# A change to a kernel

A Trainium2 kernel in Tile. Each change is traced through the code before it is run; then its result is given, and at the end why.

## The inputs

From the reference program:

~~~python
D_MODEL = 2048
BATCH = 1
SEQ = 256
DEPTH = 1
GRID_W = 64
HEAD_DIM = 128
NA_HEADS = 8
NA_WIDTH = NA_HEADS * HEAD_DIM
NA_WIN_ROWS = 8
NA_WIN_COLS = 16
DIFF_HEADS = 4
DIFF_QK_DIM = HEAD_DIM
DIFF_V_DIM = 2 * HEAD_DIM
DIFF_QK_WIDTH = DIFF_HEADS * 2 * DIFF_QK_DIM
DIFF_WIDTH = DIFF_HEADS * DIFF_V_DIM
MIX_WIDTH = NA_WIDTH + DIFF_WIDTH
IN_WIDTH = 3 * NA_WIDTH + 2 * DIFF_QK_WIDTH + DIFF_WIDTH
D_FF = -(-8 * D_MODEL // (3 * 256)) * 256
REL_BUCKETS = 32
REL_MAX_DIST = 128
Q_BLOCK = 128
LN_EPS = 1e-5
DEEPNORM_ALPHA = (2.0 * DEPTH) ** 0.25
DEEPNORM_BETA = (8.0 * DEPTH) ** -0.25
kernel_name = "hybrid_natten_diffattn_deepnorm_encoder"
_drawn_inputs = setup_inputs
def setup_inputs(seed: int = 0) -> dict:
    key = jax.random.key(seed)
    ks = jax.random.split(key, 20)
    f32 = jnp.float32
    beta = DEEPNORM_BETA
    col_scale = np.ones((IN_WIDTH,), dtype=np.float32)
    col_scale[2 * NA_WIDTH:3 * NA_WIDTH] = beta
    col_scale[IN_WIDTH - DIFF_WIDTH:] = beta
    w_in = jax.random.normal(ks[1], (DEPTH, D_MODEL, IN_WIDTH), f32) * (D_MODEL ** -0.5) * jnp.asarray(col_scale)
    return {
        'x': jax.random.normal(ks[0], (BATCH, SEQ, D_MODEL), f32),
        'ln_in_g': 1.0 + 0.02 * jax.random.normal(ks[2], (D_MODEL,), f32),
        'ln_in_b': 0.02 * jax.random.normal(ks[3], (D_MODEL,), f32),
        'w_in': w_in,
        'na_rpb': 0.1 * jax.random.normal(ks[4], (DEPTH, NA_HEADS, 2 * NA_WIN_ROWS - 1, 2 * NA_WIN_COLS - 1), f32),
        'lambda_q1': 0.1 * jax.random.normal(ks[5], (DEPTH, DIFF_QK_DIM), f32),
        'lambda_k1': 0.1 * jax.random.normal(ks[6], (DEPTH, DIFF_QK_DIM), f32),
        'lambda_q2': 0.1 * jax.random.normal(ks[7], (DEPTH, DIFF_QK_DIM), f32),
        'lambda_k2': 0.1 * jax.random.normal(ks[8], (DEPTH, DIFF_QK_DIM), f32),
        'diff_subln_g': 1.0 + 0.02 * jax.random.normal(ks[9], (DEPTH, DIFF_V_DIM), f32),
        'rel_bias_table': 0.1 * jax.random.normal(ks[10], (REL_BUCKETS, DIFF_HEADS), f32),
        'w_out': jax.random.normal(ks[11], (DEPTH, MIX_WIDTH, D_MODEL), f32) * (MIX_WIDTH ** -0.5) * beta,
        'ln1_g': 1.0 + 0.02 * jax.random.normal(ks[12], (DEPTH, D_MODEL), f32),
        'ln1_b': 0.02 * jax.random.normal(ks[13], (DEPTH, D_MODEL), f32),
        'w_gate': jax.random.normal(ks[14], (DEPTH, D_MODEL, D_FF), f32) * (D_MODEL ** -0.5) * beta,
        'w_up': jax.random.normal(ks[15], (DEPTH, D_MODEL, D_FF), f32) * (D_MODEL ** -0.5) * beta,
        'w_down': jax.random.normal(ks[16], (DEPTH, D_FF, D_MODEL), f32) * (D_FF ** -0.5) * beta,
        'ln2_g': 1.0 + 0.02 * jax.random.normal(ks[17], (DEPTH, D_MODEL), f32),
        'ln2_b': 0.02 * jax.random.normal(ks[18], (DEPTH, D_MODEL), f32),
    }
def setup_inputs(seed=0):
    import zlib
    import numpy as np
    out = dict(_drawn_inputs(seed))
    spreads = {}
    factors = {'na_rpb': 32.744,
     'lambda_k2': 7.165,
     'diff_subln_g': 22.679,
     'ln1_g': 7.96,
     'ln1_b': 7.7,
     'ln2_g': 7.858,
     'ln2_b': 8.027}
    for name, (base, spread) in spreads.items():
        noise = np.random.default_rng([zlib.crc32(name.encode()), seed]).standard_normal(out[name].shape)
        drawn = base * np.exp(spread * noise) if base else spread * noise
        out[name] = __import__('jax').numpy.asarray(drawn.astype(out[name].dtype))
    for name, factor in factors.items():
        out[name] = (out[name] * factor).astype(out[name].dtype)
    return out
~~~

## The kernel

This version passes the check below. Lines that stand in the diff are not repeated here, as marked.

~~~python
from contextlib import ExitStack
import numpy as np
import concourse.bass as bass
import concourse.tile as tile
from concourse import mybir
from concourse._compat import with_exitstack
F32 = mybir.dt.float32
F32R = mybir.dt.float32r
AF = mybir.ActivationFunctionType
ALU = mybir.AluOpType
AX = mybir.AxisListType
P = 128
S = 256
D = 2048
KT = D // P
DFF = 5632
NFC = DFF // 512
KF = DFF // P
NA_H = 8
DF_H = 4
GW = 64
ALPHA = 2.0 ** 0.25
EPS = 1e-5
# ... lines 24 to 60 stand in the diff
    tmp = ctx.enter_context(tc.tile_pool(name="tmp", bufs=2))
    slab = ctx.enter_context(tc.tile_pool(name="slab", bufs=46))
    dram = ctx.enter_context(tc.tile_pool(name="dram", bufs=1, space=bass.MemoryType.DRAM))
    ps_acc = ctx.enter_context(tc.tile_pool(name="ps_acc", bufs=6, space=bass.MemoryType.PSUM))
    ps_side = ctx.enter_context(tc.tile_pool(name="ps_side", bufs=2, space=bass.MemoryType.PSUM))
    uid = [0]
    def nm(s):
        uid[0] += 1
# ... lines 69 to 76 stand in the diff
    def load_x(t):
        for c in range(4):
            nc.sync.dma_start(chunk(h[t], c), A["x"][0, t * P : (t + 1) * P, c * 512 : (c + 1) * 512])
    def bcast_vec(ap):
        ts = [slot([P, 1024]) for _ in range(2)]
        for i in range(2):
            nc.gpsimd.dma_start(ts[i], ap[:, i * 1024 : (i + 1) * 1024].to_broadcast([P, 1024]))
        return ts
    units = []
    def add_group(name, ks, srcs, lhs):
        for i, k in enumerate(ks):
            units.append(dict(group=name, k=k, first=i == 0, last=i == len(ks) - 1, srcs=srcs, lhs=lhs))
    W_IN = A["w_in"][0]
    W_OUT = A["w_out"][0]
    W_G = A["w_gate"][0]
    W_U = A["w_up"][0]
    W_D = A["w_down"][0]
    hT, mixT, h1T, mid = {}, {}, {}, {}
    for name, off in (("dq", 3072), ("dk", 4096), ("dv", 5120), ("nq", 0), ("nk", 1024), ("nv", 2048)):
        add_group(name, range(KT), [W_IN[:, off : off + 1024]], hT)
    for n in range(2):
        add_group(("o", n), list(range(8, 16)) + list(range(8)), [W_OUT[:, n * 1024 : (n + 1) * 1024]], mixT)
    for c in range(NFC):
        add_group(("f", c), range(KT), [W_G[:, c * 512 : (c + 1) * 512], W_U[:, c * 512 : (c + 1) * 512]], h1T)
    for n in range(2):
        add_group(("d", n), range(KF), [W_D[:, n * 1024 : (n + 1) * 1024]], mid)
    U = len(units)
    raw, wh, wl = {}, {}, {}
    def load(u):
        if u >= U:
            return
        r = slot([P, 1024])
        raw[u] = r
        k, srcs = units[u]["k"], units[u]["srcs"]
        w = 1024 // len(srcs)
        for i, src in enumerate(srcs):
            nc.sync.dma_start(r[:, i * w : (i + 1) * w], src[k * P : (k + 1) * P, :])
    def split_hi(u):
        wh[u] = slot([P, 1024], F32R)
# ... lines 116 to 123 stand in the diff
            split_lo(u)
    acc = {}
# ... lines 126 to 132 stand in the diff
        xl = xl[:, t * P : (t + 1) * P]
        st, sp = un["first"], un["last"]
        hi, lo = wh[u], wl[u]
        nc.tensor.matmul(a0, xh, hi[:, :512], start=st, stop=False)
        nc.tensor.matmul(a1, xh, hi[:, 512:], start=st, stop=False)
        nc.tensor.matmul(a0, xh, lo[:, :512], start=False, stop=False)
        nc.tensor.matmul(a1, xh, lo[:, 512:], start=False, stop=False)
        nc.tensor.matmul(a0, xl, hi[:, :512], start=False, stop=sp)
        nc.tensor.matmul(a1, xl, hi[:, 512:], start=False, stop=sp)
# ... lines 142 to 159 stand in the diff
            stats[key] = small.tile([P, 4, 6], F32, tag="stats", name=nm("stats"))
        nc.vector.bn_stats(stats[key][:, c, :], src)
    def rsqrt(dst, src, mul, post=None):
        nc.gpsimd.tensor_scalar(dst, src, mul, EPS, op0=ALU.mult, op1=ALU.add)
        w = dst.shape[1]
        nc.gpsimd.tensor_tensor(dst, dst, mhalf if w == 1 else mhalf.to_broadcast([P, w]), op=ALU.pow)
        if post is not None:
            nc.gpsimd.tensor_scalar(dst, dst, post, 0.0, op0=ALU.mult, op1=ALU.add)
    def ln_end(key):
        mv[key] = small.tile([P, 2], F32, tag="mv", name=nm("mv"))
        nc.vector.bn_aggr(mv[key], stats[key])
        rstd[key] = small.tile([P, 1], F32, tag="rstd", name=nm("rstd"))
        rsqrt(rstd[key], mv[key][:, 1:2], 1.0)
    def ln_scale(key, y, g):
        nc.vector.scalar_tensor_tensor(y, y, mv[key][:, 0:1], g, op0=ALU.subtract, op1=ALU.mult)
    def ln_shift(key, y, b):
        nc.vector.scalar_tensor_tensor(y, y, rstd[key], b, op0=ALU.mult, op1=ALU.add)
    def new_T(store, tiles, j):
        hi = slot([P, 4, S], F32R)
        lo = slot([P, 4, S], F32R)
        tiles[j] = (hi, lo)
        for i in range(4):
            store[4 * j + i] = (hi[:, i, :], lo[:, i, :])
    def pe_transpose4(nat):
        bk = bank()
# ... lines 185 to 191 stand in the diff
        bv = bk.rearrange("p (a b) -> p a b", b=P)
        hs, ls = hi[:, :, t * P : (t + 1) * P], lo[:, :, t * P : (t + 1) * P]
# ... lines 194 to 222 stand in the diff
    ident = const.tile([P, P], F32, name="ident")
    nc.scalar.dma_start(ident, A["c_ident"])
    load_x(0)
    load(0)
    load(1)
    load_x(1)
    for u in range(2, NPRE):
        load(u)
    mhalf = const.tile([P, 1], F32, name="mhalf")
    nc.gpsimd.memset(mhalf, -0.5)
# ... lines 233 to 240 stand in the diff
    g_in = [slot([P, 1024]) for _ in range(2)]
# ... lines 242 to 248 stand in the diff
    def spread_end(i):
        nc.scalar.copy(chunk(g_in if i < 4 else b_in, i % 4), rows.pop(i))
    ln_chunk(("in", 0), 0, chunk(h[0], 0))
    nc.vector.tensor_tensor(gbl, gbrow, gbh.bitcast(F32), op=ALU.subtract)
    for c in range(1, 4):
        ln_chunk(("in", 0), c, chunk(h[0], c))
    ln_end(("in", 0))
    for c in range(3):
        spread(c)
        spread(4 + c)
    for i in (0, 4, 1, 5, 2, 6):
# ... lines 260 to 287 stand in the diff
    nlam = const.tile([P, 1], F32, name="nlam")
    t5 = []
    def setup():
        onehot = slot([32, 512])
        nc.gpsimd.dma_start(onehot, A["c_onehot"])
        nc.gpsimd.dma_start(rel, A["rel_bias_table"])
        lv = slot([P, 4, P])
        for i, n in enumerate(("lambda_q1", "lambda_k1", "lambda_q2", "lambda_k2")):
            nc.gpsimd.dma_start(lv[:, i, :], A[n].to_broadcast([P, P]))
# ... lines 297 to 310 stand in the diff
                t5[qt],
                bass.AP(tensor=diag_d.tensor, offset=diag_d.offset + qt * P, ap=[[1, P], [512, DF_H], [1, S]]),
            )
        lp = small.tile([P, 2, P], F32, tag="lp", name="lp", bufs=1)
# ... lines 315 to 340 stand in the diff
            nc.vector.tensor_tensor_reduce(
                out=s[:, i, :],
                in0=bk[:, i * S : (i + 1) * S],
                in1=bias[i],
                scale=1.0,
                scalar=-3.0e38,
                op0=ALU.add,
                op1=ALU.max,
# ... lines 349 to 358 stand in the diff
        for kt in range(2):
            for qt in range(2):
                nc.tensor.transpose(
                    out=bk[:, kt * S + qt * P : kt * S + (qt + 1) * P],
# ... lines 363 to 370 stand in the diff
            yield None
        free[what] -= n
    def diff_head(hd):
        while have.get("dq", 0) < 4 or have.get("dk", 0) < 4 or "setup" not in have:
            yield None
# ... lines 376 to 416 stand in the diff
        rs = small.tile([P, 2], F32, tag="rs", name=nm("rs"))
# ... lines 418 to 424 stand in the diff
                nc.tensor.transpose(
                    out=bk[:, half * S + qt * P : half * S + (qt + 1) * P],
                    in_=o[:, qt, half * P : (half + 1) * P],
                    identity=ident,
                )
        j = 2 + hd // 2
        if j not in mixT_tiles:
            new_T(mixT, mixT_tiles, j)
        hi, lo = mixT_tiles[j]
        for half in range(2):
            i = 2 * (hd % 2) + half
            src = bk[:, half * S : (half + 1) * S]
            nc.scalar.activation(hi[:, i, :], src, AF.Copy, scale=subg[:, half : half + 1])
            nc.vector.scalar_tensor_tensor(
                lo[:, i, :], src, subg[:, half : half + 1], hi[:, i, :].bitcast(F32), op0=ALU.mult, op1=ALU.subtract
# ... lines 440 to 451 stand in the diff
                    offset=rpb.offset + hd * 15 * 31 + (7 - qr) * 31 - 48,
                    ap=[[1, GW], [31, 4], [1, GW]],
                ),
            )
# ... lines 456 to 465 stand in the diff
                nb[:, qt, :].rearrange("p (a b) -> p a b", b=GW)[:, :, ::-1],
                cap.rearrange("p (a b) -> p a b", b=GW),
# ... lines 468 to 500 stand in the diff
            new_T(mixT, mixT_tiles, j)
        hi, lo = mixT_tiles[j]
# ... lines 503 to 519 stand in the diff
        if name in ("dq", "dk", "nq", "nk"):
            nat = slot([P, 1024])
# ... lines 522 to 539 stand in the diff
            for i in range(2):
                y = chunk(h[t], 2 * n + i)
                nc.vector.scalar_tensor_tensor(y, y, ALPHA, a[i], op0=ALU.mult, op1=ALU.add)
                ln_chunk(("1", t), 2 * n + i, y)
            if n == 0 and t == 1:
                ln1["g"] = bcast_vec(A["ln1_g"])
# ... lines 546 to 562 stand in the diff
                ln2["g"] = bcast_vec(A["ln2_g"])
                ln2["b"] = bcast_vec(A["ln2_b"])
# ... lines 565 to 571 stand in the diff
        ln_chunk(("2", t), c, y)
# ... lines 573 to 610 stand in the diff
            f = u < NF0 or FFN <= u < FFN + NF1
            yield 0, u, f
# ... lines 613 to 623 stand in the diff
                yield 1, t1, False
                t1 += 1
    def last_steps():
        us = range(U - L2, U)
# ... lines 628 to 633 stand in the diff
                xh, xl = (x[:, P:] for x in mid[units[u]["k"]])
                nc.tensor.matmul(a, xh, wh[u][:, sl], start=False, stop=False)
# ... lines 636 to 657 stand in the diff
def _constants():
    limits = [8, 12, 16, 23, 32, 46, 64, 91]
    onehot = np.zeros((32, 512), np.float32)
    for i in range(511):
        r = i - 255
        n = abs(r)
        b = n if n < 8 else 7 + sum(n >= x for x in limits)
        onehot[b + (16 if r > 0 else 0), 510 - i] = 1.0
    q = np.arange(128)[:, None] % GW
    k = np.arange(256)[None, :] % GW
    start = np.clip(q - 8, 0, GW - 16)
    cap = np.where((k >= start) & (k < start + 16), np.float32(3e38), np.float32(MASKED)).astype(np.float32)
    return {"c_onehot": onehot, "c_cap": cap, "c_ident": np.eye(128, dtype=np.float32)}
def kernel(**inputs):
    import concourse.bacc as _bacc
    import concourse.tile as _tile
    from concourse import mybir as _mybir
    from concourse.bass_utils import run_bass_kernel_spmd as _run
    nc = _bacc.Bacc("TRN2", target_bir_lowering=False, num_devices=1)
    arrays, args = {}, {}
    given = {name: np.ascontiguousarray(inputs[name]) for name in _INS}
    given["na_rpb"] = np.ascontiguousarray(inputs["na_rpb"][..., ::-1])
    given.update(_constants())
    for name, a in given.items():
        if a.ndim == 1:
            a = a.reshape(1, -1)
        arrays[f"in_{name}_dram"] = a
        args[name] = nc.dram_tensor(f"in_{name}_dram", a.shape, _mybir.dt.from_np(a.dtype), kind="ExternalInput").ap()
    out = nc.dram_tensor("out_0_dram", (1, S, D), F32, kind="ExternalOutput").ap()
    with _tile.TileContext(nc) as tc:
        layer_kernel(tc, args, out)
    r = _run(nc, [arrays], core_ids=[0])
    return r.results[0]["out_0_dram"]
~~~

## The check

Each version is built for the chip and then run in the instruction-level simulator with its race detector on. The run must end, and the outputs must be finite and agree with the reference within bounds. A version can fail by a data race, a semaphore race, a deadlock, NaN or inf, wrong values, a read of memory that it has not written, or a refusal by the build. The simulator fills memory that was never written with NaN and refuses most reads of bytes that still belong to an earlier tile. Tile gives a tile its slot at its first write; tiles of one tag take their slots in the order in which the code first writes them, while other ready work may be reordered; a deadlock over slots is found when the kernel is built.

## Change 1, to the kernel above

~~~diff
--- before.py
+++ after.py
@@ -24,37 +24,141 @@
 LAM_INIT = 0.8 - 0.6 * 1.0
 QSCALE = 128.0 ** -0.5
 MASKED = -1e30
+ALL = slice(None)
+SLACK = 1.6
+BACKLOG = 3.0
+SPARE = 1.5
+URGENT = 3
+class Engine:
+    def __init__(self, timed, engine, name):
+        self.timed, self.engine, self.name = timed, engine, name
+    def __getattr__(self, op):
+        def call(*args, **kw):
+            result = getattr(self.engine, op)(*args, **kw)
+            outs, ins = [], []
+            for i, (key, x) in enumerate([("", x) for x in args] + list(kw.items())):
+                if hasattr(x, "tensor") and hasattr(x, "ap"):
+                    (outs if key in ("out", "accum_out") or (i == 0 and not key) else ins).append(x)
+            self.timed.note(self.name, op, outs, ins)
+            return result
+        return call
+class Timed:
+    LATENCY = dict(pe=0.2, act=0.15, dve=0.13, pool=0.1, dma=1.2)
+    def __init__(self, nc):
+        self.nc = nc
+        self.clock = dict(pe=0.0, act=0.0, dve=0.0, pool=0.0, dma=0.7)
+        self.cells = {}
+        self.tensor = Engine(self, nc.tensor, "pe")
+        self.scalar = Engine(self, nc.scalar, "act")
+        self.vector = Engine(self, nc.vector, "dve")
+        self.gpsimd = Engine(self, nc.gpsimd, "pool")
+        self.sync = Engine(self, nc.sync, "sp")
+    def __getattr__(self, name):
+        return getattr(self.nc, name)
+    def times(self, ap):
+        name, dims = ap.tensor.name, list(ap.ap)
+        if name not in self.cells:
+            self.cells[name] = (np.zeros(64), np.zeros(64))
+        at = np.array([ap.offset % dims[0][0] if dims[0][0] > 0 else 0])
+        for step, num in dims[1:]:
+            at = np.add.outer(at, np.arange(num) * step).ravel()
+        return (*self.cells[name], np.unique(at // 64 % 64))
+    def ready(self, *aps):
+        return max([float(w[c].max()) for w, _, c in map(self.times, aps)], default=0.0)
+    def idle(self, *aps):
+        return max([float(max(w.max(), r.max())) for w, r, _ in map(self.times, aps)], default=0.0)
+    def note(self, name, op, outs, ins):
+        n = max(int(np.prod([c for _, c in list(x.ap)[1:]])) for x in outs + ins)
+        start = self.ready(*ins)
+        for w, r, c in map(self.times, outs):
+            start = max(start, float(r[c].max()), float(w[c].max()) if name != "pe" and op != "dma_start" else 0.0)
+        if op == "dma_start":
+            dims = [c for _, c in list(outs[0].ap)]
+            rows = np.prod(dims[:-1])
+            if name in self.clock:
+                start = self.clock[name] = max(self.clock[name], start) + (1.05 if name == "pool" else 0.1)
+            end = max(self.clock["dma"], start) + float(max(rows * dims[-1] * 4 / 360e3, rows * 0.0026))
+            if name == "pool":
+                end += 2.0
+            name = "dma"
+        else:
+            first = str(ins[0].dtype) if ins else ""
+            wide = any(bass.MemoryType.PSUM in str(getattr(x.tensor, "_space", "")) for x in ins)
+            m = int(np.prod([c for _, c in list(outs[0].ap)[1:]]))
+            if name == "pe":
+                cost = 0.107 if op == "transpose" else m / 2400 * (4 if first.endswith("float32") else 1) + 0.003
+            elif name == "act":
+                cost = 0.1 + n / 1200
+            elif name == "dve":
+                fast = op in ("tensor_scalar", "tensor_copy") and not wide
+                cost = 0.07 + n / (1920 if fast else 960)
+            else:
+                cost = 0.1 + n / 400
+            end = max(self.clock[name], start) + cost
+        self.clock[name] = end
+        for w, r, c in map(self.times, ins):
+            r[c] = np.maximum(r[c], end)
+        for w, r, c in map(self.times, outs):
+            w[c] = end + self.LATENCY[name]
+    def follows(self, tile, last):
+        self.times(tile)[1][:] = self.idle(last)
 class Side:
-    def __init__(self):
-        self.now = 0
+    def __init__(self, nc, banks):
+        self.nc, self.banks = nc, banks
         self.tasks = []
-    def add(self, gen, wait=1, first=False):
-        self.tasks.insert(0 if first else len(self.tasks), [self.now + abs(wait), wait > 0, gen])
-    def run(self):
-        self.now += 1
-        left = {True: 1, False: 2}
+    def add(self, gen, first=False):
+        task = [None, gen]
+        self.tasks.insert(0 if first else len(self.tasks), task)
+    def advance(self, task):
+        try:
+            task[0] = next(task[1])
+        except StopIteration:
+            self.tasks.remove(task)
+    def look(self):
         for task in list(self.tasks):
-            when, kind, gen = task
-            if when > self.now or not left[kind]:
-                continue
-            try:
-                wait = next(gen)
-            except StopIteration:
-                self.tasks.remove(task)
-                left[kind] -= 1
-                continue
-            if wait is not None:
-                left[kind] -= 1
-                task[0], task[1] = self.now + abs(wait), wait > 0
+            if task[0] is None:
+                self.advance(task)
+    def at(self, task):
+        engine, aps = task[0]
+        when = self.nc.ready(*aps)
+        return max(when, self.nc.idle(*self.banks[-2:-1])) if engine == "pe" else when
+    def elementwise(self, now, backlog):
+        for _ in range(4):
+            self.look()
+            done = False
+            for task in list(self.tasks):
+                if task[0] is None or task[0][0] == "pe":
+                    continue
+                clock = self.nc.clock[task[0][0]]
+                if clock < now + backlog and self.at(task) <= max(clock, now):
+                    self.advance(task)
+                    done = True
+            if not done:
+                return
+    def best(self):
+        self.look()
+        stages = [(self.at(t), i) for i, t in enumerate(self.tasks) if t[0] is not None and t[0][0] == "pe"]
+        if not stages:
+            return None, 1e9
+        now = self.nc.clock["pe"]
+        for when, i in stages:
+            if when + SLACK <= now:
+                return self.tasks[i], when
+        when, i = min(stages)
+        return self.tasks[i], when
     def drain_until(self, cond):
-        for _ in range(10000):
+        for _ in range(1000):
+            self.look()
             if cond():
                 return
-            self.run()
+            for task in list(self.tasks):
+                if task[0] is not None:
+                    self.advance(task)
+                    break
         raise RuntimeError("side work does not end")
 @with_exitstack
 def layer_kernel(ctx: ExitStack, tc: tile.TileContext, A: dict, out: bass.AP):
-    nc = tc.nc
+    nc = Timed(tc.nc)
     ctx.enter_context(tc.manual_schedule())
     const = ctx.enter_context(tc.tile_pool(name="const", bufs=1))
     small = ctx.enter_context(tc.tile_pool(name="small", bufs=4))
@@ -69,8 +173,24 @@
         return f"{s}_{uid[0]}"
     def slot(shape, dt=F32):
         return slab.tile(shape, dt, tag="slab", name=nm("sl"))
+    rings = {}
+    def ring(tag, bufs, shape=(P, 2, S), dt=F32):
+        tiles = rings.setdefault(tag, [])
+        tiles.append(tmp.tile(list(shape), dt, tag=tag, name=nm(tag), bufs=bufs))
+        if len(tiles) > bufs:
+            nc.follows(tiles[-1], tiles[-1 - bufs])
+        return tiles[-1]
+    banks, accs = [], []
     def bank():
-        return ps_side.tile([P, 512], F32, tag="side", name=nm("bk"))
+        banks.append(ps_side.tile([P, 512], F32, tag="side", name=nm("bk")))
+        if len(banks) > 2:
+            nc.follows(banks[-1], banks[-3])
+        return banks[-1]
+    def acc_bank():
+        accs.append(ps_acc.tile([P, 512], F32, tag="acc", name=nm("acc")))
+        if len(accs) > 6:
+            nc.follows(accs[-1], accs[-7])
+        return accs[-1]
     h = [[slot([P, 1024]) for _ in range(2)] for _ in range(2)]
     def chunk(ts, c):
         return ts[c // 2][:, (c % 2) * 512 : (c % 2) * 512 + 512]
@@ -116,8 +236,7 @@
         nc.scalar.activation(wh[u], raw[u], AF.Copy)
     def split_lo(u):
         wl[u] = slot([P, 1024], F32R)
-        engine = nc.gpsimd if on_pool(u) else nc.vector
-        engine.tensor_tensor(wl[u], raw[u], wh[u].bitcast(F32), op=ALU.subtract)
+        nc.vector.tensor_tensor(wl[u], raw[u], wh[u].bitcast(F32), op=ALU.subtract)
     def split(u):
         if u not in wh:
             split_hi(u)
@@ -126,7 +245,7 @@
     def mm_step(t, u):
         un = units[u]
         if un["first"]:
-            acc[t] = [ps_acc.tile([P, 512], F32, tag="acc", name=nm("acc")) for _ in range(2)]
+            acc[t] = [acc_bank() for _ in range(2)]
         a0, a1 = acc[t]
         xh, xl = un["lhs"][un["k"]]
         xh = xh[:, t * P : (t + 1) * P]
@@ -142,18 +261,21 @@
     def mm_step32(t, u, lhs):
         un = units[u]
         if un["first"]:
-            acc[t] = [ps_acc.tile([P, 512], F32, tag="acc", name=nm("acc")) for _ in range(2)]
+            acc[t] = [acc_bank() for _ in range(2)]
         for i, a in enumerate(acc[t]):
             nc.tensor.matmul(
                 a, lhs[un["k"]], raw[u][:, i * 512 : (i + 1) * 512], start=un["first"], stop=un["last"]
             )
     FFN = 8 * KT
-    POOL_PARTS = 3
     WARM = 14
-    NF0, NF1, L1, L2 = 8, 6, 5, 6
-    AHEAD, NPRE = 6, 7
-    def on_pool(u):
-        return u < NF0 + 4 and u % 2 == 0 or FFN <= u < FFN + NF1 + 6 and u % 2 == 0
+    NF0 = 8
+    NF1 = 8
+    L1 = 5
+    L2 = 6
+    R0 = 3
+    R1 = 8
+    AHEAD = 6
+    NPRE = 7
     stats, mv, rstd = {}, {}, {}
     def ln_chunk(key, c, src):
         if key not in stats:
@@ -185,7 +307,7 @@
         for i in range(4):
             nc.tensor.transpose(out=bk[:, i * P : (i + 1) * P], in_=nat[:, i * P : (i + 1) * P], identity=ident)
         return bk
-    side = Side()
+    side = Side(nc, banks)
     have = {}
     hT_tiles, h1T_tiles, mid_tiles, mixT_tiles = {}, {}, {}, {}
     def evac_T(bk, hi, lo, t):
@@ -194,29 +316,45 @@
         nc.scalar.activation(hs, bv, AF.Copy)
         nc.vector.tensor_tensor(ls, bv, hs.bitcast(F32), op=ALU.subtract)
     whole = {"in": {}, "1": {}}
-    def ln_stage(key, t, c, g, b, store, tiles, n_whole):
-        if c not in tiles:
-            new_T(store, tiles, c)
-        bk = pe_transpose4(chunk(h[t], c))
-        if c < 3:
-            ln_scale((key, t), chunk(h[t], c + 1), chunk(g, c + 1))
-            ln_shift((key, t), chunk(h[t], c + 1), chunk(b, c + 1))
-        if t == 0 and 4 * c < n_whole:
-            f = tmp.tile([P, 4, P], F32, tag="nb", name=nm("f"))
-            nc.scalar.copy(f, bk.rearrange("p (a b) -> p a b", b=P))
-            hi, lo = tiles[c]
-            nc.gpsimd.tensor_copy(hi[:, :, :P], f)
-            nc.gpsimd.tensor_tensor(lo[:, :, :P], f, hi[:, :, :P].bitcast(F32), op=ALU.subtract)
-            for i in range(4):
-                whole[key][4 * c + i] = f[:, i, :]
-        else:
-            evac_T(bk, *tiles[c], t)
-        have[key, t, c] = 1
-    warm = tmp.tile([P, 512], mybir.dt.bfloat16, tag="s", name="warm", bufs=4)
+    def ln_side(key, t, g, b, store, tiles, n_whole):
+        def apply():
+            for c in range(4):
+                ln_scale((key, t), chunk(h[t], c), chunk(g, c))
+                ln_shift((key, t), chunk(h[t], c), chunk(b, c))
+                have[key, t, c, "norm"] = 1
+                yield "dve", []
+        side.add(apply(), first=True)
+        for c in range(4):
+            while (key, t, c, "norm") not in have:
+                yield None
+            yield "pe", [chunk(h[t], c)]
+            if c not in tiles:
+                new_T(store, tiles, c)
+            bk = pe_transpose4(chunk(h[t], c))
+            if t == 0 and 4 * c < n_whole:
+                f = ring("nb", 2, (P, 4, P))
+                nc.scalar.copy(f, bk.rearrange("p (a b) -> p a b", b=P))
+                for i in range(4):
+                    whole[key][4 * c + i] = f[:, i, :]
+                have[key, "whole", c] = 1
+                side.add(whole_split(key, c, f, tiles[c]))
+            else:
+                evac_T(bk, *tiles[c], t)
+                have[key, t, c] = 1
+    def whole_split(key, c, f, parts):
+        hi, lo = (x[:, :, :P] for x in parts)
+        while (key, 1, 3) not in have:
+            yield None
+        yield "act", [f]
+        nc.scalar.activation(hi, f, AF.Copy)
+        yield "dve", [hi]
+        nc.vector.tensor_tensor(lo, f, hi.bitcast(F32), op=ALU.subtract)
+        have[key, 0, c] = 1
+    warm = ring("s", 4, (P, 512), mybir.dt.bfloat16)
     nc.vector.memset(warm, 0.0)
     tiny = const.tile([P, 1], F32, name="tiny")
     nc.scalar.activation(tiny, warm[:, :1], AF.Identity)
-    gbrow = tmp.tile([P, 512], F32, tag="nb", name="gbrow")
+    gbrow = ring("nb", 2, (P, 512))
     nc.gpsimd.memset(gbrow, 0.0)
     for i, n in enumerate(("ln_in_g", "ln_in_b")):
         nc.scalar.dma_start(gbrow[i * 4 : (i + 1) * 4, :], A[n].rearrange("o (c n) -> (o c) n", n=512))
@@ -233,8 +371,9 @@
     bk = bank()
     for i in range(WARM):
         nc.tensor.matmul(bk, warm[:, :P], warm, start=True, stop=True)
-    gbh = tmp.tile([P, 512], F32R, tag="o", name="gbh")
-    gbl = tmp.tile([P, 512], F32R, tag="o", name="gbl")
+    nc.clock["pe"] *= 2
+    gbh = ring("o", 2, (P, 512), F32R)
+    gbl = ring("o", 2, (P, 512), F32R)
     nc.scalar.activation(gbh, gbrow, AF.Copy)
     pick = const.tile([P, 8], F32R, name="pick")
     nc.scalar.activation(pick, ident[:, :8], AF.Copy)
@@ -242,7 +381,7 @@
     b_in = [slot([P, 1024]) for _ in range(2)]
     rows = {}
     def spread(i):
-        rows[i] = ps_acc.tile([P, 512], F32, tag="acc", name=nm("row"))
+        rows[i] = acc_bank()
         p = pick[:, i : i + 1].to_broadcast([P, P])
         nc.tensor.matmul(rows[i], p, gbh, start=True, stop=False)
         nc.tensor.matmul(rows[i], p, gbl, start=False, stop=True)
@@ -260,28 +399,19 @@
         spread_end(i)
     spread(3)
     spread(7)
-    ln_scale(("in", 0), chunk(h[0], 0), chunk(g_in, 0))
-    ln_shift(("in", 0), chunk(h[0], 0), chunk(b_in, 0))
-    ln_stage("in", 0, 0, g_in, b_in, hT, hT_tiles, NF0)
+    side.add(ln_side("in", 0, g_in, b_in, hT, hT_tiles, NF0))
+    side.look()
     spread_end(3)
     spread_end(7)
-    ln_stage("in", 0, 1, g_in, b_in, hT, hT_tiles, NF0)
-    def ln_in_rest():
-        ln_stage("in", 0, 2, g_in, b_in, hT, hT_tiles, NF0)
-        yield 1
+    def ln_in_second():
         for i in range(4):
+            yield "dve", [chunk(h[1], i)]
             ln_chunk(("in", 1), i, chunk(h[1], i))
         ln_end(("in", 1))
-        ln_stage("in", 0, 3, g_in, b_in, hT, hT_tiles, NF0)
-        yield -1
-        ln_scale(("in", 1), chunk(h[1], 0), chunk(g_in, 0))
-        ln_shift(("in", 1), chunk(h[1], 0), chunk(b_in, 0))
-        yield 1
-        for c in range(4):
-            ln_stage("in", 1, c, g_in, b_in, hT, hT_tiles, NF0)
-            yield 1
-        side.add(setup(), 4)
-    side.add(ln_in_rest(), 1)
+        yield "dve", [mv["in", 1]]
+        yield from ln_side("in", 1, g_in, b_in, hT, hT_tiles, NF0)
+        side.add(setup())
+    side.add(ln_in_second())
     cap = const.tile([P, S], F32, name="cap")
     rel = const.tile([32, DF_H], F32, name="rel")
     subg = const.tile([P, 2], F32, name="subg")
@@ -297,14 +427,14 @@
         with nc.allow_non_contiguous_dma(reason="256 scalars"):
             nc.gpsimd.dma_start(subg, A["diff_subln_g"].rearrange("o (j p) -> p (o j)", p=P))
         nc.gpsimd.dma_start(cap, A["c_cap"])
-        yield 8
+        yield "pe", [rel, onehot]
         bk = bank()
         nc.tensor.matmul(bk[:DF_H, :], rel, onehot, start=True, stop=True)
         diag = small.tile([DF_H, 512], F32, tag="diag", name="diag", bufs=1)
         nc.vector.tensor_copy(diag, bk[:DF_H, :])
         diag_d = dram.tile([DF_H, 512], F32, name="diag_d")
         nc.gpsimd.dma_start(diag_d, diag)
-        yield -4
+        yield "dve", [diag]
         for qt in range(2):
             t5.append(slot([P, DF_H, S]))
             nc.gpsimd.dma_start(
@@ -315,26 +445,37 @@
         nc.vector.tensor_tensor(lp, lv[:, 0:4:2, :], lv[:, 1:4:2, :], op=ALU.mult)
         ls = const.tile([P, 2], F32, name="ls")
         nc.vector.reduce_sum(ls, lp, axis=AX.X)
-        yield -2
+        yield "act", [ls]
         nc.scalar.activation(ls, ls, AF.Exp)
-        yield -2
+        yield "dve", [ls]
         nc.vector.tensor_tensor(nlam, ls[:, 1:2], ls[:, 0:1], op=ALU.subtract)
         nc.vector.tensor_scalar(nlam, nlam, -LAM_INIT, None, op0=ALU.add)
         have["setup"] = 1
     qk = {}
     vt = {}
+    def split_out(dst, src):
+        hi, lo = dst
+        nc.scalar.activation(hi, src, AF.Copy)
+        nc.vector.tensor_tensor(lo, src, hi.bitcast(F32), op=ALU.subtract)
+    def mm3(out, x, y, start=True, stop=True):
+        (xh, xl), (yh, yl) = x, y
+        nc.tensor.matmul(out, xh, yh, start=start, stop=False)
+        nc.tensor.matmul(out, xh, yl, start=False, stop=False)
+        nc.tensor.matmul(out, xl, yh, start=False, stop=stop)
+    def cut(parts, *index):
+        return tuple(x[index] for x in parts)
     def qk_side(name, t, nat):
         for n in range(2):
             if (name, n) not in qk:
-                qk[name, n] = slot([P, 4, S])
-            bk = bank()
-            for i in range(4):
-                nc.tensor.transpose(out=bk[:, i * P : (i + 1) * P], in_=nat[:, n * 512 + i * P : n * 512 + (i + 1) * P], identity=ident)
-            nc.vector.tensor_copy(qk[name, n][:, :, t * P : (t + 1) * P], bk.rearrange("p (a b) -> p a b", b=P))
+                qk[name, n] = (slot([P, 4, S], F32R), slot([P, 4, S], F32R))
+            src = nat[:, n * 512 : (n + 1) * 512]
+            yield "pe", [src]
+            bk = pe_transpose4(src)
+            cols = slice(t * P, (t + 1) * P)
+            split_out(cut(qk[name, n], ALL, ALL, cols), bk.rearrange("p (a b) -> p a b", b=P))
             have[name] = have.get(name, 0) + 1
-            yield 2
     def heads(name, hm):
-        return qk[name, hm // 4][:, hm % 4, :]
+        return cut(qk[name, hm // 4], ALL, hm % 4, ALL)
     def softmax(s, bk, bias, sums):
         mx = small.tile([P, 2], F32, tag="mx", name=nm("mx"), bufs=8)
         for i in range(2):
@@ -349,10 +490,10 @@
                 accum_out=mx[:, i : i + 1],
             )
         nc.vector.tensor_scalar(mx, mx, -1.0, None, op0=ALU.mult)
-        yield -2
+        yield "act", [mx]
         for i in range(2):
             nc.scalar.activation(s[:, i, :], s[:, i, :], AF.Exp, bias=mx[:, i : i + 1], accum_out=sums[:, i : i + 1])
-        yield -2
+        yield "dve", [s, sums]
         nc.vector.reciprocal(sums, sums)
     def probs_T(blocks, dsts):
         bk = bank()
@@ -363,8 +504,8 @@
                     in_=blocks[qt][:, kt * P : (kt + 1) * P],
                     identity=ident,
                 )
-        nc.scalar.copy(dsts[0], bk[:, :S])
-        nc.vector.tensor_copy(dsts[1], bk[:, S:])
+        for kt in range(2):
+            split_out(dsts[kt], bk[:, kt * S : (kt + 1) * S])
     free = dict(s=4, o=2, nb=2)
     def take(what, n):
         while free[what] < n:
@@ -376,41 +517,40 @@
         yield from take("s", 2)
         w = []
         for qt in range(2):
+            yield "pe", [x for n in ("dq", "dk") for m in range(2) for x in heads(n, 2 * hd + m)]
             bk = bank()
             for m in range(2):
-                nc.tensor.matmul(
+                mm3(
                     bk[:, m * S : (m + 1) * S],
-                    heads("dq", 2 * hd + m)[:, qt * P : (qt + 1) * P],
+                    cut(heads("dq", 2 * hd + m), ALL, slice(qt * P, (qt + 1) * P)),
                     heads("dk", 2 * hd + m),
-                    start=True,
-                    stop=True,
                 )
-            s = tmp.tile([P, 2, S], F32, tag="s", name=nm("s"), bufs=4)
+            s = ring("s", 4)
             r = small.tile([P, 2], F32, tag="sums", name=nm("sums"), bufs=8)
             yield from softmax(s, bk, [t5[qt][:, hd, ::-1]] * 2, r)
             nc.vector.tensor_tensor(r[:, 1:2], r[:, 1:2], nlam, op=ALU.mult)
             nc.vector.tensor_scalar(s[:, 1, :], s[:, 1, :], r[:, 1:2], None, op0=ALU.mult)
             nc.vector.scalar_tensor_tensor(s[:, 0, :], s[:, 0, :], r[:, 0:1], s[:, 1, :], op0=ALU.mult, op1=ALU.add)
             w.append(s[:, 0, :])
-            yield 1 if qt == 0 else 3
+        yield "pe", w
         pt = [heads(n, 2 * hd) for n in ("dq", "dk")]
         probs_T(w, pt)
         free["s"] += 2
-        yield 3
         while "dv" not in have or have["dv"] < 2:
             yield None
         yield from take("o", 1)
+        yield "pe", [*pt[0], *pt[1], *vt["dv", 0], *vt["dv", 1]]
         bk = bank()
         for qt in range(2):
             for kt in range(2):
-                nc.tensor.matmul(
+                mm3(
                     bk[:, qt * S : (qt + 1) * S],
-                    pt[kt][:, qt * P : (qt + 1) * P],
-                    vt["dv", kt][:, hd * S : (hd + 1) * S],
+                    cut(pt[kt], ALL, slice(qt * P, (qt + 1) * P)),
+                    cut(vt["dv", kt], ALL, slice(hd * S, (hd + 1) * S)),
                     start=kt == 0,
                     stop=kt == 1,
                 )
-        o = tmp.tile([P, 2, S], F32, tag="o", name=nm("o"))
+        o = ring("o", 2)
         ms = small.tile([P, 2], F32, tag="ms", name=nm("ms"))
         for qt in range(2):
             nc.scalar.activation(o[:, qt, :], bk[:, qt * S : (qt + 1) * S], AF.Square, accum_out=ms[:, qt : qt + 1])
@@ -418,7 +558,7 @@
         rsqrt(rs, ms, 1.0 / S, 1.0 - LAM_INIT)
         for qt in range(2):
             nc.vector.tensor_scalar(o[:, qt, :], bk[:, qt * S : (qt + 1) * S], rs[:, qt : qt + 1], None, op0=ALU.mult)
-        yield 4
+        yield "pe", [o]
         bk = bank()
         for half in range(2):
             for qt in range(2):
@@ -440,12 +580,11 @@
             )
             have["mix", 8 + 2 * hd + half] = 1
         free["o"] += 1
-        yield 1
     rpb = A["na_rpb"]
     def na_bias(hd):
-        nb = tmp.tile([P, 2, S], F32, tag="nb", name=nm("nb"))
+        nb = ring("nb", 2)
         for qr in range(4):
-            nc.sync.dma_start(
+            nc.gpsimd.dma_start(
                 nb[(qr % 2) * GW : (qr % 2 + 1) * GW, qr // 2, :].rearrange("p (a b) -> p a b", b=GW),
                 bass.AP(
                     tensor=rpb.tensor,
@@ -456,10 +595,11 @@
         return nb
     def na_head(hd):
         yield from take("nb", 1)
+        yield "pool", []
         nb = na_bias(hd)
-        yield -6
+        yield "dve", [nb]
         yield from take("s", 1)
-        s = tmp.tile([P, 2, S], F32, tag="s", name=nm("s"), bufs=4)
+        s = ring("s", 4)
         for qt in range(2):
             nc.vector.tensor_tensor(
                 s[:, qt, :].rearrange("p (a b) -> p a b", b=GW),
@@ -468,33 +608,35 @@
                 op=ALU.min,
             )
         free["nb"] += 1
-        yield 1
         while have.get("nq", 0) < 4 or have.get("nk", 0) < 4:
             yield None
+        yield "pe", [*heads("nq", hd), *heads("nk", hd)]
         bk = bank()
         for qt in range(2):
-            nc.tensor.matmul(
+            mm3(
                 bk[:, qt * S : (qt + 1) * S],
-                heads("nq", hd)[:, qt * P : (qt + 1) * P],
+                cut(heads("nq", hd), ALL, slice(qt * P, (qt + 1) * P)),
                 heads("nk", hd),
-                start=True,
-                stop=True,
             )
         r = small.tile([P, 2], F32, tag="sums", name=nm("sums"), bufs=8)
         yield from softmax(s, bk, [s[:, 0, :], s[:, 1, :]], r)
         for qt in range(2):
             nc.vector.tensor_scalar(s[:, qt, :], s[:, qt, :], r[:, qt : qt + 1], None, op0=ALU.mult)
-        yield 3
+        yield "pe", [s]
         pt = [heads(n, hd) for n in ("nq", "nk")]
         probs_T([s[:, 0, :], s[:, 1, :]], pt)
         free["s"] += 1
-        yield 3
         while have.get("nv", 0) < 2:
             yield None
+        yield "pe", [*pt[0], *pt[1], *vt["nv", 0], *vt["nv", 1]]
         bk = bank()
         for kt in range(2):
-            nc.tensor.matmul(
-                bk[:, :S], vt["nv", kt][:, hd * P : (hd + 1) * P], pt[kt], start=kt == 0, stop=kt == 1
+            mm3(
+                bk[:, :S],
+                cut(vt["nv", kt], ALL, slice(hd * P, (hd + 1) * P)),
+                pt[kt],
+                start=kt == 0,
+                stop=kt == 1,
             )
         j = hd // 4
         if j not in mixT_tiles:
@@ -503,17 +645,12 @@
         nc.scalar.activation(hi[:, hd % 4, :], bk[:, :S], AF.Copy)
         nc.vector.tensor_tensor(lo[:, hd % 4, :], bk[:, :S], hi[:, hd % 4, :].bitcast(F32), op=ALU.subtract)
         have["mix", hd] = 1
-        yield 1
     def mid_side(c, t, m):
+        yield "pe", [m]
         hi, lo = mid_tiles[c]
         evac_T(pe_transpose4(m), hi, lo, t)
         have["mid", c, t] = 1
-        yield 1
     ln1 = {}
-    def ln1_side(t):
-        for c in range(4):
-            ln_stage("1", t, c, ln1["g"], ln1["b"], h1T, h1T_tiles, NF1)
-            yield 1
     ln2 = {}
     def group_end(t, name):
         a = acc.pop(t)
@@ -522,18 +659,17 @@
             sc = QSCALE if name[1] == "q" else 1.0
             nc.scalar.activation(nat[:, :512], a[0], AF.Copy, scale=sc)
             nc.vector.tensor_scalar(nat[:, 512:], a[1], sc, None, op0=ALU.mult)
-            side.add(qk_side(name, t, nat), 2, first=True)
+            side.add(qk_side(name, t, nat), first=True)
             if t == 1 and name == "dk":
                 for hd in range(DF_H):
-                    side.add(diff_head(hd), 2 + hd)
-            if t == 1 and name == "nk":
+                    side.add(diff_head(hd))
+            if t == 1 and name == "nq":
                 for hd in range(NA_H):
-                    side.add(na_head(hd), -1 - 2 * hd)
+                    side.add(na_head(hd))
         elif name in ("dv", "nv"):
-            v = slot([P, 1024])
-            vt[name, t] = v
-            nc.scalar.copy(v[:, :512], a[0])
-            nc.vector.tensor_copy(v[:, 512:], a[1])
+            vt[name, t] = (slot([P, 1024], F32R), slot([P, 1024], F32R))
+            for i in range(2):
+                split_out(cut(vt[name, t], ALL, slice(i * 512, (i + 1) * 512)), a[i])
             have[name] = have.get(name, 0) + 1
         elif name[0] == "o":
             n = name[1]
@@ -546,17 +682,15 @@
                 ln1["b"] = bcast_vec(A["ln1_b"])
             if n == 1:
                 ln_end(("1", t))
-                ln_scale(("1", t), chunk(h[t], 0), chunk(ln1["g"], 0))
-                ln_shift(("1", t), chunk(h[t], 0), chunk(ln1["b"], 0))
-                side.add(ln1_side(t), 4, first=True)
+                side.add(ln_side("1", t, ln1["g"], ln1["b"], h1T, h1T_tiles, NF1), first=True)
         elif name[0] == "f":
             c = name[1]
             if c not in mid_tiles:
                 new_T(mid, mid_tiles, c)
-            m = tmp.tile([P, 512], F32, tag="s", name=nm("s"), bufs=4)
+            m = ring("s", 4, (P, 512))
             nc.scalar.activation(m, a[0], AF.Silu)
             nc.vector.tensor_tensor(m, m, a[1], op=ALU.mult)
-            side.add(mid_side(c, t, m), 3)
+            side.add(mid_side(c, t, m))
         else:
             n = name[1]
             if n == 0 and t == 0:
@@ -565,7 +699,7 @@
             for i in range(2):
                 ffn_end(t, 2 * n + i, a[i])
             if n == 1:
-                finish(t)
+                side.add(finish(t))
     def ffn_end(t, c, a):
         y = chunk(h[t], c)
         nc.vector.scalar_tensor_tensor(y, y, ALPHA, a, op0=ALU.mult, op1=ALU.add)
@@ -573,38 +707,23 @@
     def finish(t):
         key = ("2", t)
         ln_end(key)
-        nmr = small.tile([P, 1], F32, tag="nmr", name=nm("nmr"))
-        nc.gpsimd.tensor_tensor(nmr, mv[key][:, 0:1], rstd[key], op=ALU.mult)
-        nc.gpsimd.tensor_scalar(nmr, nmr, -1.0, None, op0=ALU.mult)
-        def parts(i):
-            sl = slice(i * 256 % 1024, i * 256 % 1024 + 256)
-            return [x[i // 4][:, sl] for x in (h[t], ln2["g"], ln2["b"])], slice(i * 256, i * 256 + 256)
-        def store(cols, y):
-            nc.sync.dma_start(out[0, t * P : (t + 1) * P, cols], y)
-        for i in range(POOL_PARTS):
-            (y, g, b), cols = parts(i)
-            nc.scalar.activation(y, y, AF.Identity, scale=rstd[key], bias=nmr)
-            nc.gpsimd.tensor_tensor(y, y, g, op=ALU.mult)
-            nc.gpsimd.tensor_tensor(y, y, b, op=ALU.add)
-        for i in range(POOL_PARTS, 8):
-            (y, g, b), cols = parts(i)
-            ln_scale(key, y, g)
-            ln_shift(key, y, b)
-            store(cols, y)
-        for i in range(POOL_PARTS):
-            (y, g, b), cols = parts(i)
-            nc.scalar.dma_start(out[0, t * P : (t + 1) * P, cols], y)
-    def need(t, u):
-        un = units[u]
-        g, k = un["group"], un["k"]
-        if g in ("dq", "dk", "dv", "nq", "nk", "nv"):
-            side.drain_until(lambda: ("in", t, k // 4) in have)
-        elif g[0] == "o":
-            side.drain_until(lambda: ("mix", k) in have)
-        elif g[0] == "f":
-            side.drain_until(lambda: ("1", t, k // 4) in have)
-        else:
-            side.drain_until(lambda: ("mid", k // 4, t) in have)
+        for c in range(4):
+            y = chunk(h[t], c)
+            ln_scale(key, y, chunk(ln2["g"], c))
+            ln_shift(key, y, chunk(ln2["b"], c))
+            nc.sync.dma_start(out[0, t * P : (t + 1) * P, c * 512 : (c + 1) * 512], y)
+            yield "dve", []
+    def wanted(t, u, whole):
+        g, k = units[u]["group"], units[u]["k"]
+        if g[0] == "o":
+            return "mix", k
+        if g[0] == "d" and isinstance(g, tuple):
+            return "mid", k // 4, t
+        return "in" if u < FFN else "1", "whole" if whole else t, k // 4
+    def possible(t, u, whole):
+        return wanted(t, u, whole) in have
+    def need(t, u, whole=False):
+        side.drain_until(lambda: possible(t, u, whole))
     def steps():
         t1 = 0
         for u in range(U):
@@ -613,11 +732,11 @@
             if f:
                 continue
             if u < FFN - 40:
-                behind = max(1, NF0 - (u - NF0) // 3)
+                behind = max(1, NF0 - (u - NF0) // R0)
             elif u < FFN:
                 behind = max(1, L1 - (FFN - 1 - u) // 3) if u < FFN - 1 else 0
             elif u < U - 30:
-                behind = max(1, NF1 - (u - FFN - NF1) // 8)
+                behind = max(1, NF1 - (u - FFN - NF1) // R1)
             else:
                 behind = max(1, L2 - (U - 1 - u) // 3) if u < U - 1 else 0
             while t1 <= u - behind and t1 < U - L2:
@@ -628,6 +747,7 @@
         for u in us:
             split(u)
             need(1, u)
+        side.drain_until(lambda: not side.tasks)
         for i, a in enumerate(acc[1]):
             sl = slice(i * 512, i * 512 + 512)
             for u in us:
@@ -636,22 +756,42 @@
                 nc.tensor.matmul(a, xh, wl[u][:, sl], start=False, stop=False)
                 nc.tensor.matmul(a, xl, wh[u][:, sl], start=False, stop=u == U - 1)
             ffn_end(1, 2 + i, a)
-        finish(1)
+        for _ in finish(1):
+            pass
+    def operands(t, u, whole):
+        need(t, u, whole)
+        un = units[u]
+        if whole:
+            return [raw[u], lhs_whole(u)[un["k"]]]
+        return [wh[u], wl[u], *(x[:, t * P : (t + 1) * P] for x in un["lhs"][un["k"]])]
+    def lhs_whole(u):
+        return whole["in" if u < FFN else "1"]
     order = list(steps())
     for i, (t, u, f) in enumerate(order):
         if t == 0:
             load(u + NPRE)
-        for _, v, fv in order[i : i + AHEAD]:
-            if not fv:
+        coming = [v for _, v, fv in order[i : i + AHEAD] if not fv and v not in wh]
+        for v in coming:
+            if (0, v, False) in order[i : i + URGENT] or (1, v, False) in order[i : i + URGENT]:
                 split(v)
-        need(t, u)
+        for _ in range(8):
+            now = nc.clock["pe"]
+            side.elementwise(now, BACKLOG)
+            for v in coming:
+                if v not in wh and nc.ready(raw[v]) <= now and max(nc.clock["act"], nc.clock["dve"]) <= now + SPARE:
+                    split(v)
+            task, when = side.best()
+            main = nc.ready(*operands(t, u, f)) if possible(t, u, f) else 1e9
+            if task is None or (when + SLACK > now and when + SLACK > main):
+                break
+            side.advance(task)
+        aps = operands(t, u, f)
         if f:
-            mm_step32(t, u, whole["in" if u < FFN else "1"])
+            mm_step32(t, u, lhs_whole(u))
         else:
             mm_step(t, u)
         if units[u]["last"]:
             group_end(t, units[u]["group"])
-        side.run()
     last_steps()
 _INS = ['x', 'ln_in_g', 'ln_in_b', 'w_in', 'na_rpb', 'lambda_q1', 'lambda_k1', 'lambda_q2', 'lambda_k2',
         'diff_subln_g', 'rel_bias_table', 'w_out', 'ln1_g', 'ln1_b', 'w_gate', 'w_up', 'w_down', 'ln2_g', 'ln2_b']
~~~

### Trace

1. The diff in order.
   - `Engine`/`Timed` wrap `nc` and keep a model clock per engine. `Side` now takes generators that yield `(engine, aps)` or `None`.
   - `ring`, `bank` and `acc_bank` allocate tags s(4), o(2), nb(2), side(2) and acc(6).
   - `split_lo` moves from Pool to Vector. `NF1` goes 6 to 8.
   - `ln_stage` becomes `ln_side` plus `whole_split`.
   - q, k, v and the probabilities become F32R hi/lo pairs fed to `mm3`, so `qk` takes 16 slab slots in place of 8 and `vt` 8 in place of 4.
   - `na_bias` DMAs move to the gpsimd queue, and na heads are added at nq's end.
   - `finish` is a generator on Vector only. `wanted`/`possible`/`need` and the main loop are rewritten.

2. Wrapper. Does it drop a call or a result? `result = getattr(self.engine, op)(*args, **kw)` runs first and is returned; `note` only updates numpy arrays and the model clocks. For `memset(warm, 0.0)`, outs is [warm] and ins is []; `start = self.ready()` gives `default=0.0`, and `ins[0]` is guarded by `if ins`. A sync DMA has name "sp", skips `if name in self.clock`, and is renamed "dma", which has a clock and a latency. A broadcast leading step of 0 is guarded by `dims[0][0] > 0`. Names are unique through `nm`.

3. Startup order. `side.add(ln_side("in", 0, ...))` and then `side.look()` come before `spread_end(3)` and `spread_end(7)`. Could `g_in` chunk 3 be read before it is written? `look` iterates over a copy holding one task. That task adds `apply` at the front and yields `None` on the missing "norm" key. `apply` is not advanced until the main loop, after both `spread_end` calls. The eight rows against six acc banks: six are spread, those six are evacuated, then two more follow.

4. `ln_side`, t=0. `apply` normalises chunk c in place and sets "norm". The transposing generator waits for that key, so chunk c is transposed only after its shift. c=0 and 1 satisfy `4 * c < 8`, so f0 and f1 take nb tiles after `gbrow`. f1 takes the place of `gbrow`, whose last read (`gbl`) is already issued. `whole_split` later writes `hi[:, :, :P]`, while t=1's `evac_T` writes columns P onward, so the halves are disjoint and both are written.

5. Does anything read `hT` columns 0..127 of c=0 early? Units 0..7 at t=0 are f steps that use `whole`. Units 8..15 need ("in",0,2) or ("in",0,3), set by `evac_T`. Unit 16 (k=0) needs ("in",0,0), set only at the end of `whole_split`, and `need` drains for it. `whole_split` waits for ("in",1,3), which `ln_in_second` supplies without any main step. At the FFN, `behind` is 0 at u=FFN-1, so group ("o",1) ends for t=1 and `ln_side("1",1)` is queued before unit FFN. No circle forms.

6. PSUM side banks, bufs 2. Is a bank held across a yield? `softmax` writes s from bk before its first yield. `setup` copies `diag` before yielding. The `diff_head` PV stage squares and scales out of bk before `yield "pe", [o]`. `qk_side`, `mid_side` and the na PV stage evacuate at once. Every bank's readers are therefore issued before another generator allocates.

7. `mm3` flags. For scores, m=0 issues start, none, none-with-stop into columns 0..255; m=1 then starts in 256..511. The Trainium skill's PSUM page says a first matmul clears written-bits over the whole bank without touching data. The m=0 sum is already complete, so losing its bits does no harm. In PV, kt=0 has `start=True, stop=False` and kt=1 has `start=False, stop=True`, and qt=0 finishes before qt=1 starts. The groups never interleave.

8. Operands. `heads` returns two [128,256] F32R views; `cut(..., slice(qt*P, ...))` gives a [128,128] stationary operand. hi is written as F32R by an ACT copy and lo as F32R by Vector, so both factors share a dtype. `nv` slices are [128,128] and `pt[kt]` is [128,256]. All of these lie in SBUF. Transposes still take F32 tiles with `ident`.

9. Overwriting q and k with probabilities: `pt = [heads(n, 2 * hd) ...]` is rewritten in `probs_T`. The scores of both qt for that head are issued earlier in the same generator, and no other head reads index 2*hd. PV then reads both parts that `split_out` wrote.

10. The s, o and nb counts. Diff heads take 2 of 4 s and give them back after `probs_T`, before the wait on dv; na heads take 1. Could na heads holding four s while waiting on nk block a diff head for ever? nk comes from main steps, and main needs mix only in the o groups, so that resolves. `m = ring("s", 4, ...)` bypasses `take`, but FFN starts only after all mixing ended, and each m is consumed by a short PE stage within the 32 steps of a group.

11. Slab, 46 slots, the riskiest item. During nq: h 4, hT 8, dq/dk 16/2 = 8, dv 4, t5 2, total 26. With behind 1, two used units hold 4, about three split ahead hold 6, and about four raw hold 4: 40. Diff mixT adds up to 4: 44. If no diff head had finished when nq's four qk slots and a `nat` arrive, the count would be 49. Do they finish? Scores and probabilities need only dq, dk and setup, so they can run during dv's 32 steps. PV is then ready at dv's end with about 32 nq steps before nq's second half, and `best` puts stages overdue by `SLACK` first. That frees 14 slots.

12. Later slab points. In nv: h 4, hT 8, nq/nk 8, nv 4, diff mixT 4, stream 14, nat 2, total 44. In o: h 4, mixT 8, nq/nk/nv 12, stream about 20 near the end; but `need` on mix 0..7 ends the na heads inside group ("o",0), before the lag grows. Late FFN: h 4, h1T 8, mid 20, stream 14, total 46. Splits there are lazier than before, holding raw (1) rather than wh and wl (2). A blocked raw load waits on matmuls whose operands are already allocated. The `NF1 = 8` lag is largest while mid is nearly empty: 12 + 14 + 10 plus mid 2 to 4, about 40.

13. Main loop names. `operands` for a non-f step reads `wh[u]`; `URGENT` covers index i itself, so `split` has run. `raw[v]` in `coming` is at most six t=0 units on, and loads run seven ahead. `last_steps` splits its units, drains all tasks (`finish(0)` included), and runs `finish(1)` to its end. `ln_end` creates mv and rstd before use, and each output chunk is stored after its shift.

14. DMA move. `na_bias` on gpsimd has no cast or transpose, inner runs of 64 elements, and 256 rows per DMA. Vector's bias read comes later in the code and Tile supplies the wait.

15. Weighing: no value, operand or ordering fault was found. What remains is slot pressure near 44 to 46 that rests on diff heads completing early in nq, which the overdue rule in `best` closes. The forecast is a pass, with a slot deadlock as the main alternative.

Verdict before the run: it passes the check (chance of passing: 75 in 100).

### Result

The version passed the check.

## Why change 1 passed

A near version produced NaN or inf:

~~~text
output 0 (1, 256, 2048): relative error nan (under 2e-2 is asked for); farthest at (0, 0, 512): nan for 1.6641837358474731; 196608 of 524288 elements are not finite
~~~

From that version to this one:

~~~diff
--- before.py
+++ after.py
@@ -748,4 +748,5 @@
             split(u)
             need(1, u)
+        side.drain_until(lambda: not side.tasks)
         for i, a in enumerate(acc[1]):
             sl = slice(i * 512, i * 512 + 512)
~~~

The likeliest break was the new `side.add(finish(t))`. `finish` used to run to its end inside `group_end`; it is now a generator that stores one 512-column chunk per advance and yields `"dve", []`.

`finish(0)` is queued at t=0, u = U-1. At that point `behind` is 0 and `t1 < U - L2` leaves a single main step, (1, U-7). After it only `need(1, u)` touches the side tasks. That returns as soon as its condition holds, and `look` advances only tasks whose entry is `None`. In code, `side.drain_until(lambda: not side.tasks)` is what advances the remaining parts.

The near version lacks exactly this line. Its message counts 196608 non-finite elements, which is 3 × 128 × 512, and the index it gives as farthest is (0, 0, 512). That fits chunk 0 of rows 0 to 127 stored and chunks 1 to 3 never issued. The DRAM output kept its unwritten NaN.

Likely, the one main step advanced the task once through `look`, and the modelled Vector clock then stood beyond `now + backlog`. This count was not run.

The deciding rule is the code's: an unfinished generator emits no further instructions. The NaN fill is the check's. In the earlier kernel the direct call `finish(t)` gave the protection.

On a chip. No chip run of this version is shown, and a pass in the simulator leaves that open.

The trace in hindsight. Step 13 decided it: "drains all tasks (`finish(0)` included)".

Step 1, "a generator on Vector only": `finish` also calls `ln_end`, whose `rsqrt` uses `nc.gpsimd`, and it stores through `nc.sync`. In the same step "`split_lo` moves from Pool to Vector" is too broad: before, only units for which `on_pool(u)` held used Pool, and the others were already on Vector.

Step 11, "the count would be 49": with no diff head finished, mixT's 4 slots do not exist, because `new_T` runs in a head's last stage; on the same stream figure it is 40 + 4 + 1 = 45.

Step 12, "mid 20": `NFC` is 11, so mid reaches 22 once the last f group has ended at t=0, by which time t=1 needs at most the last pair of h1T. It also omits the four `ln1` slots in the o groups.

The stream sizes in steps 11 and 12 are guesses. The pass settles the slot doubt.

To carry over. When a final store moves from a direct call into a queued generator, check that something advances that generator to its end after the last scheduled step, not only while a later step needs its result.
